# A change to a kernel

A Trainium2 kernel in raw Bass. Each change is traced through the code before it is run; then its result is given, and at the end why.

## The inputs

From the reference program:

~~~python
D_MODEL = 1024
BATCH = 1
SEQ = 1024
DEPTH = 1
HEAD_DIM = 64
MIX_WIDTH = D_MODEL
NSA_HEADS = (MIX_WIDTH // 2) // HEAD_DIM
NSA_KV_GROUPS = 2
NSA_GROUP_SIZE = NSA_HEADS // NSA_KV_GROUPS
NSA_WIDTH = NSA_HEADS * HEAD_DIM
NSA_KV_WIDTH = NSA_KV_GROUPS * HEAD_DIM
CMP_BLOCK = 32
CMP_STRIDE = 16
CMP_HIDDEN = 256
SEL_BLOCK = 64
SEL_TOPK = 16
SEL_FORCE = 1e4
WINDOW = 512
Q_BLOCK = 128
RWKV_HEADS = (MIX_WIDTH - NSA_WIDTH) // HEAD_DIM
RWKV_WIDTH = RWKV_HEADS * HEAD_DIM
DECAY_LORA = 64
AAA_LORA = 64
GATE_LORA = 128
RWKV_GN_EPS = 64e-5
D_FF = 2816
MEM_TOKENS = 256
MEM_HEADS = 4
MEM_HEAD_DIM = D_MODEL // MEM_HEADS
ROPE_THETA = 10000.0
NORM_EPS = 1e-6
NEG_INF = -1e30
NSA_SPLITS = (NSA_WIDTH,) + (NSA_KV_WIDTH,) * 6 + (3 * NSA_HEADS,)
RWKV_SPLITS = (RWKV_WIDTH,) * 3 + (DECAY_LORA, AAA_LORA, GATE_LORA)
NSA_COLS = sum(NSA_SPLITS)
RWKV_COLS = sum(RWKV_SPLITS)
IN_COLS = NSA_COLS + RWKV_COLS
kernel_name = 'hybrid_nsa_rwkv7_macaron_block'
~~~

The reference program's inputs, by name, type and shape:

~~~text
x: float32 [1, 1024, 1024]
mem: float32 [1, 256, 1024]
ffn1_pre_g: float32 [1, 1024]
ffn1_w_gate: float32 [1, 1024, 2816]
ffn1_w_up: float32 [1, 1024, 2816]
ffn1_w_down: float32 [1, 2816, 1024]
ffn1_post_g: float32 [1, 1024]
mix_pre_g: float32 [1, 1024]
w_in: float32 [1, 1024, 3096]
cmp_pe_k: float32 [1, 32, 64]
cmp_w1_k: float32 [1, 2048, 256]
cmp_w2_k: float32 [1, 256, 64]
cmp_pe_v: float32 [1, 32, 64]
cmp_w1_v: float32 [1, 2048, 256]
cmp_w2_v: float32 [1, 256, 64]
nsa_out_g: float32 [1, 512]
rwkv_mu: float32 [1, 1792]
rwkv_w0: float32 [1, 512]
rwkv_w2: float32 [1, 64, 512]
rwkv_a0: float32 [1, 512]
rwkv_a2: float32 [1, 64, 512]
rwkv_g2: float32 [1, 128, 512]
rwkv_k_k: float32 [1, 512]
rwkv_k_a: float32 [1, 512]
rwkv_r_k: float32 [1, 512]
rwkv_gn_g: float32 [1, 512]
rwkv_gn_b: float32 [1, 512]
w_out: float32 [1, 1024, 1024]
mix_post_g: float32 [1, 1024]
mem_pre_g: float32 [1, 1024]
mem_kv_g: float32 [1, 1024]
mem_wq: float32 [1, 1024, 1024]
mem_wk: float32 [1, 1024, 1024]
mem_wv: float32 [1, 1024, 1024]
mem_wo: float32 [1, 1024, 1024]
mem_post_g: float32 [1, 1024]
ffn2_pre_g: float32 [1, 1024]
ffn2_w_gate: float32 [1, 1024, 2816]
ffn2_w_up: float32 [1, 1024, 2816]
ffn2_w_down: float32 [1, 2816, 1024]
ffn2_post_g: float32 [1, 1024]
~~~

## The kernel

This version passes the check below. Parts that the changes do not touch are left out, as marked.

~~~python
from contextlib import ExitStack, contextmanager, nullcontext
import numpy as np
import concourse.bass as bass
from concourse import mybir
P = 128
F32 = mybir.dt.float32
F32R = mybir.dt.float32r
ALU = mybir.AluOpType
ACT = mybir.ActivationFunctionType
AX_X = mybir.AxisListType.X
D = 1024
T = 1024
KD = D // P
TT = T // P
# ... lines 15 to 21 left out
    def sem(self, name):
        self.taken.append(self.nc.alloc_semaphore(name=name))
        return self.taken[-1]
# ... lines 25 to 52 left out
def sbuf(nc, ctx, name, shape, dt=F32):
    PLACE[name] = (nc.sbuf_base + 31) // 32 * 32
    return ctx.enter_context(nc.sbuf_tensor(name, shape, dt))
def same_place(nc, name, of, shape, dt, skip=0):
    return nc.alloc_sbuf_tensor_at(name, shape, dt, offset=PLACE[of] + skip)
SBUF_TOP = 229344
def make_masks(nc):
    masks, at = {}, SBUF_TOP
    for name, width in (("mask_causal", T), ("m_gram", 2 * CH), ("m_low", CH), ("m_one", CH), ("m_lev", LEVELS * CH), ("eye", CH)):
# ... lines 62 to 65 left out
    tiles, at = {}, PLACE["fr_lg"]
    for name, shape, dt in (("kc", [P, 2, NB + 1], F32R), ("V0", [P, PAIRS, CH], F32), ("V1", [P, PAIRS, CH], F32), ("decay_x", [P, 2, NCH], F32),
                            ("cmp_mask", [P, TT, NB], F32), ("row_ok", [P, 1], F32)):
# ... lines 69 to 73 left out
    src = rv_dram[c * CH:(c + 1) * CH, :].rearrange("t (q p) -> t q p", p=P)
# ... lines 75 to 80 left out
def psum(nc, ctx, name, shape, dt=F32):
# ... lines 82 to 93 left out
    def event(e, eng, us, *after_, late=HOP):
        engine[e], takes[e], needs[e], lag[e] = eng, us, [x for x in after_ if x], late
# ... lines 96 to 203 left out
def ffn_products(core, tag, w_gate, w_up, w_down, kept_dram, hi, lo, y, consts, x_in, x_out, post_gain, spare, lo_name, work_name, half_done=None, first_gain=None,
# ... lines 205 to 208 left out
    PAIRS = F // (2 * P)
    LAST = PAIRS - 1
    before, after = first_gain is not None, next_gain is not None
# ... lines 212 to 216 left out
    with core.stage() as ctx:
# ... lines 218 to 341 left out
        def mm_through(q, chunk, half=1):
# ... lines 343 to 399 left out
        def row(v):
            return v.rearrange("(o n) -> o n", o=1).broadcast_to([P, D])
        @block.sync
        def _(sp):
# ... lines 404 to 436 left out
            if before:
                load_first(0)
                sp.dma_start(g_first, row(first_gain)).then_inc(first_gain_in, 16)
# ... lines 440 to 465 left out
            def load_b(k, chunk):
# ... lines 467 to 474 left out
                j, col = ((0, 0), (0, 1), (1, 1), (1, 0))[k]
# ... lines 476 to 502 left out
            for e in plan:
# ... lines 504 to 511 left out
                elif e[0] == "load_g":
                    sp.wait_ge(split_lo, split_at(LAST, S1))
                    sp.dma_start(g_post, row(post_gain)).then_inc(gains_in, 16)
                    if after:
                        sp.dma_start(g_next, row(next_gain)).then_inc(gains_in, 16)
# ... lines 517 to 538 left out
        def _(act):
# ... lines 540 to 665 left out
            def take(q, half):
                act.wait_ge(dn_mm, mm_through(q, SIX - 1, half))
# ... lines 668 to 670 left out
                nc.scalar.copy(result(0, 0, half) if q == 0 else result(1, 1, half), down_banks(q, half)).then_inc(dn_taken, 1)
# ... lines 672 to 725 left out
        def _(dve):
# ... lines 727 to 734 left out
            def first_sums():
                for h in range(2):
                    dve.wait_ge(first_prod[h], 2)
                nc.vector.tensor_tensor(c[:, 2, 1, :], part0[:, 0, :], part0[:, 1, :], ALU.add).then_inc(first_sum, 1)
# ... lines 739 to 747 left out
            def w_sums(i):
                dve.wait_ge(raw_in, i * 32 + BEGUN)
                nc.vector.tensor_tensor(s1, w_of(1, 0), w_of(1, 1), ALU.add).then_inc(summed_w, 1)
# ... lines 751 to 963 left out
            for e in plan:
# ... lines 965 to 989 left out
                elif e[0] == "half_gain":
                    dve.wait_ge(half_summed, 1)
                    nc.vector.tensor_scalar(half_stats[:, 1:2], half_stats[:, 0:1], 4.0 / D, NORM_EPS * 4, ALU.mult, ALU.add).then_inc(half_mean, 1)
# ... lines 993 to 997 left out
                elif e[0] == "scale" and halved(e[1]):
# ... lines 999 to 1003 left out
                    for h, gained in enumerate((y[:, t, 0:HALF], ps[:, 5, :])):
                        nc.vector.scalar_tensor_tensor(out=x_of(t)[:, half_at(h)], in0=gained, scalar=rstd, in1=x_of(t)[:, half_at(h)],
                                                       op0=ALU.mult, op1=ALU.add).then_inc(x_added, 1)
                elif e[0] == "scale":
# ... lines 1008 to 1015 left out
                    nc.vector.tensor_tensor(x_of(t), x_of(t), y[:, t, :], ALU.add).then_inc(x_added, 1)
# ... lines 1017 to 1199 left out
def shape_tables():
    half, NB = 32, 63
    inv = np.power(np.float32(10000.0), -np.arange(half, dtype=np.float32) / np.float32(half)).astype(np.float32)
    def angles(pos):
        ang = (pos.astype(np.float32)[None, :] * inv[:, None]).astype(np.float32)
        return np.cos(ang).astype(np.float32), np.sin(ang).astype(np.float32)
    c, s = angles(np.arange(T))
    cc, cs = angles(np.arange(NB) * 16 + 31)
    t = np.arange(P)
    neg = np.float32(-1e30)
    zero = np.zeros((P, T - P), np.float32)
    tok = np.arange(T).reshape(TT, P)
    cmp_ok = (np.arange(NB) * 16 + 31)[None, None, :] <= tok.T[:, :, None]
    return {
        "ident_": np.eye(P, dtype=np.float32),
        "cos_t": np.tile(c, (4, 1)),
        "sin_t": np.concatenate([-s, s, -s, s]),
        "ccos": np.tile(cc, (2, 2)),
        "csin": np.tile(np.concatenate([-cs, cs]), (1, 2)),
        "mask_causal": np.concatenate([zero, np.where(t[None, :] > t[:, None], neg, np.float32(0))], 1),
        "mask_window": np.concatenate([np.where(t[None, :] <= t[:, None], neg, np.float32(0)), zero[:, 0:3 * P],
                                       np.where(t[None, :] > t[:, None], neg, np.float32(0))], 1),
        "mask_cmp": np.where(cmp_ok, np.float32(0), neg).astype(np.float32),
        "mask_row_ok": (t >= 31).astype(np.float32)[:, None],
        **recurrence_tables(),
    }
CH = 64
NCH = T // CH
PAIRS = 4
RW = PAIRS * P
DH = 64
NB = 63
CMP_COL = 5 * P
LEVELS = 5
UNITS = TT * PAIRS
def key_blocks(u):
    i = u // PAIRS
    first = max(0, i - 4)
    return ([(1, b, b * P) for b in range(i + 1)] + [(2, first + m, m * P) for m in range(i + 1 - first)] +
            [(0, 0, CMP_COL)])
# ... lines 1240 to 1260 left out
def in_order(engine, takes, needs, lag=None, tiling=None):
    lag = lag or {}
    users = {e: [] for e in needs}
    for e, before in needs.items():
# ... lines 1265 to 1282 left out
    while any(ready.values()):
        at, eng = min((max(free[g], min(r.values())), g) for g, r in ready.items() if r)
        e = max((x for x, t in ready[eng].items() if t <= at), key=lambda x: rank[x] + STAY * (x in tiled and tiled[x] == now))
# ... lines 1286 to 1298 left out
def joint_plan():
    engine, takes, needs = {}, {}, {}
    def event(e, eng, us, *after):
        engine[e], takes[e], needs[e] = eng, us, [x for x in after if x]
    for s in range(4 * UNITS):
# ... lines 1304 to 1310 stand in the diff
    for n, (u, f) in enumerate(FILLS):
        m = len(turns(u)[f])
        event(("bank", n), "pe", 0.23 * m, ("scale", last_step(u, f)), n and ("copy", n - 1))
        event(("copy", n), "act" if n % 2 else "dve", 0.1 + 0.25 * m, ("bank", n), n >= 2 and ("values", n - 2))
# ... lines 1315 to 1325 left out
    for c in range(NCH):
        for n, name in enumerate(PRODUCTS):
# ... lines 1328 to 1352 left out
        event(("early_hi", part), "act", 0.0, ("mix_y", 2) if part else ("mix_o",), ("exp", 4 * UNITS - 1),
              ("out_of", NCH - 1, "wu"), ("early_hi", 0) if part else ("root_y", 2))
        event(("early_w", part), "dve", 0.0, ("out_of", NCH - 1, "s" if part else "gr"), part and ("early_w", 0))
# ... lines 1356 to 1363 stand in the diff
            [x[:, 3 * PAIRS:4 * PAIRS] for x in parts])
def rows_of(h):
    return slice(h * CH, (h + 1) * CH)
# ... lines 1367 to 1377 left out
    src = ops_dram[which].rearrange("(q p) t -> p q t", p=P)[:, :, c * CH:(c + 1) * CH]
# ... lines 1379 to 1383 left out
def load_across(sp, c, ARx, ops_dram, ops_in):
    for w, which in enumerate((0, 3)):
        src = ops_dram[which].rearrange("(q p) t -> p q t", p=P)[:, 2:4, c * CH:(c + 1) * CH]
        load_pairs(sp, ARx[c % 2][:, :, w, :], src, not crossed(c), ops_in[c % 2])
# ... lines 1388 to 1402 stand in the diff
                     ops, ops_in, keys_in, q_in, kv_stored, early, vectors, mix_in, gain_in, lead, begin, slab_in, w_hi, masks, masks_in, first, first_in):
    nc = core.nc
    ident, eps = consts["ident"], consts["eps"]
    SCALE = DH ** -0.5
# ... lines 1407 to 1414 stand in the diff
        win = sbuf(nc, ctx, f"{tag}_win", [P, 2, 2, CMP_COL + P])
        vs = sbuf(nc, ctx, f"{tag}_vs", [P, TT, P])
        sbuf(nc, ctx, f"{tag}_first", [P, 2, T])
        assert PLACE[f"{tag}_first"] == PLACE["fr_lg"]
        kc, V, decay_x, cmp_mask, row_ok = first["kc"], [first["V0"], first["V1"]], first["decay_x"], first["cmp_mask"], first["row_ok"]
# ... lines 1420 to 1423 left out
        den = sbuf(nc, ctx, f"{tag}_den", [P, 8, 2])
        rden = sbuf(nc, ctx, f"{tag}_rden", [P, 8, 2])
        coef = sbuf(nc, ctx, f"{tag}_coef", [P, 8, 2])
        probT = sbuf(nc, ctx, f"{tag}_probT", [P, 2, 4, P])
        o_sq = sbuf(nc, ctx, f"{tag}_o_sq", [P, PAIRS, P])
        window = sbuf(nc, ctx, f"{tag}_window", [P, 5 * P])
        s_ps = psum(nc, ctx, f"{tag}_s_ps", [P, T])
        t_ps = psum(nc, ctx, f"{tag}_t_ps", [P, 4, P])
        o_ps = psum(nc, ctx, f"{tag}_o_ps", [P, 4, P])
        def two(name, *shape):
            return [sbuf(nc, ctx, f"{tag}_{name}{j}", [P, PAIRS, *shape]) for j in range(2)]
        (AR, B, K), ARx = chunk_ops(ops), across_of(hi)
        GB, L = two("GB", 4, CH), two("L", CH)
        LTm = [sbuf(nc, ctx, f"{tag}_LTm{j}", [P, LEVELS, PAIRS, CH]) for j in range(2)]
        GK, AX = two("GK", 2, CH), two("AX", 2, CH)
        T0, YT = two("T0", CH), two("YT", 2, CH)
        WU, GR, M = two("WU", 2, CH), two("GR", 2, CH), two("M", CH)
# ... lines 1441 to 1446 stand in the diff
        padded = core.sem(f"{tag}_padded")
        causal_in, gram_in, low_in, levels_in, eye_in = masks_in
# ... lines 1449 to 1454 stand in the diff
        inverted = core.sem(f"{tag}_inverted")
        weighted = core.sem(f"{tag}_weighted")
        scaled = core.sem(f"{tag}_scaled")
# ... lines 1458 to 1475 left out
        def numbered(names):
            return {name: k + 1 for k, name in enumerate(names)}
# ... lines 1478 to 1483 left out
        def over_pairs(tile):
            return tile.unsqueeze(1).broadcast_to([P, PAIRS, CH])
        def result(j, at, width=CH):
            return ps[j][:].rearrange("p b (x c) -> p b x c", x=2)[:, :, :, at * CH:at * CH + width]
# ... lines 1488 to 1491 left out
        def all_pairs(mask):
            n = mask.shape[-1]
            return mask.unsqueeze(1).unsqueeze(1).broadcast_to([P, 2, 2, n])
# ... lines 1495 to 1498 left out
        def chunk(c):
            return slice(c * CH, (c + 1) * CH)
        def rows(h):
            return slice(h * CH, (h + 1) * CH)
        def of_tile(i):
            return slice(i * P, (i + 1) * P)
        @block.sync
        def _(sp):
            begin(sp)
            for dst, src in ((vs, v_tok[0]), (vw, v_tok[1])):
                sp.dma_start(dst[:], src.rearrange("(t p) c -> p t c", p=P)).then_inc(values_in, 16)
            sp.wait_ge(padded, 3)
# ... lines 1511 to 1521 stand in the diff
                        sp.wait_ge(products[j], through(pn, c, name))
                        load_across(sp, c + 2, ARx, ops_dram, ops_in)
                        for which in range(3):
# ... lines 1525 to 1532 left out
        @block.gpsimd
        def _(pool):
            nc.gpsimd.memset(M[0][:], 0.0).then_inc(zeroed, 1)
# ... lines 1536 to 1541 stand in the diff
                nc.gpsimd.tensor_tensor(out, in0, in1, how).then_inc(by_pool[j], 1)
            def levels(c):
                j = c % 2
                for lv in range(1, LEVELS):
                    op(j, LTm[j][:, lv], GB[j][:, :, 0, :], over_pairs(m_lev[:, lv, :]), ALU.mult)
            for e in plan:
# ... lines 1548 to 1551 left out
                if e[0] == "fold":
# ... lines 1553 to 1556 left out
                    nc.gpsimd.tensor_tensor(o_sq[:, 0, :], o_sq[:, 0, :], o_sq[:, u % PAIRS, :], ALU.add).then_inc(folded, 1)
                if e[0] == "masked":
# ... lines 1559 to 1563 left out
                    op(j, T0[j][:], T0[j][:], over_pairs(eye[:]), ALU.add)
# ... lines 1565 to 1570 left out
        def _(pe):
            def score(s):
                u, k = s // 4, s % 4
                i, pair = u // PAIRS, u % PAIRS
                head, g = 2 * pair + k % 2, pair // 2
                if s % 8 == 0:
# ... lines 1577 to 1601 stand in the diff
                pe.wait_ge(scaled, steps_through(last_step(u, f)))
                if n:
                    pe.wait_ge(copied[(n - 1) % 2], (n - 1) // 2 + 1)
                for m, (br, blk, col) in enumerate(turns(u)[f]):
                    for h in range(2):
                        src = (sel if br == 1 else win)[:, u % 2, h, col:col + P]
                        mm = nc.tensor.transpose(t_ps[:, 2 * m + h, :], src, ident[:])
                mm.then_inc(flipped, 1)
            def values(n):
# ... lines 1611 to 1619 left out
                for m, (br, blk, col) in enumerate(blocks):
# ... lines 1621 to 1631 left out
            def recur(c, name):
# ... lines 1633 to 1639 left out
                def at(p, r, block, width=CH):
                    return ps[j][rows(r), p // 2, (p % 2 * 4 + block) * CH:(p % 2 * 4 + block) * CH + width]
                corners = [(p, r, 1 - r if p >= 2 and name not in STRAIGHT else r) for p in (0, 2, 1, 3) for r in range(2)]
                def group(*parts):
                    for block, lhsT_of, rhs_of, width in parts:
                        for p, r, to in corners:
                            mm = nc.tensor.matmul(at(p, to, block, width), lhsT_of(p)[rows(r)], rhs_of(p)[rows(r)], start=True, stop=True)
# ... lines 1647 to 1651 left out
                def sum_of(*terms):
                    for n in range(2):
                        for x_, (lhsT_of, rhs_of) in enumerate(terms):
# ... lines 1655 to 1723 left out
            for e in plan:
                if e[0] == "score":
                    score(e[1])
# ... lines 1727 to 1746 left out
        def _(act):
            def exps(s):
                u, k, i, cols, slot = step_of(s)
                act.wait_ge(biased, steps_through(s))
                nc.scalar.activation(slot[:, 0:cols], slot[:, 0:cols], ACT.Exp, bias=bias[:, s % 8, 1:2], scale=-1.0,
                                     accum_out=den[:, s % 8, 1:2]).then_inc(exped, 1)
                if k >= 2:
                    at = slot[:, CMP_COL:CMP_COL + NB]
# ... lines 1755 to 1829 left out
        def _(dve):
            def bias_of(s):
                u, k, i, cols, slot = step_of(s)
                dve.wait_ge(scored, s + 1)
                if u >= 2:
# ... lines 1835 to 1841 stand in the diff
                    nc.vector.tensor_tensor_reduce(slot[:, at], s_ps[:, at], cmp_mask[:, i, :], -SCALE, FAR, ALU.add,
                                                   ALU.min, bias[:, s % 8, 0:1]).then_inc(biased, 1)
            def scale(s):
                u, k, i, cols, slot = step_of(s)
                head = u % PAIRS * 2 + k % 2
                dve.wait_ge(exped, steps_through(s))
                of = slice(1, 2) if k < 2 else slice(0, 2)
                gate_of = gates[:, i, head * 3 + 1:head * 3 + 2] if k < 2 else gates[:, i, head * 3:head * 3 + 3:2]
# ... lines 1850 to 1857 left out
                nc.vector.tensor_scalar(slot[:, 0:cols], slot[:, 0:cols], coef[:, s % 8, 1:2], None, ALU.mult).then_inc(scaled, 1)
                if k >= 2:
                    at = slot[:, CMP_COL:CMP_COL + NB]
                    nc.vector.tensor_scalar(at, at, coef[:, s % 8, 0:1], None, ALU.mult).then_inc(scaled, 1)
            def recur(c, name):
# ... lines 1863 to 1875 left out
                elif name == "tf":
                    op(by_bank(YT[j][:, :, 1, :]), result(j, 0), by_bank(YT[j][:, :, 1, :]), ALU.add)
                elif name[0] == "t":
                    op(by_bank(T0[j][:]), result(j, 0), by_bank(T0[j][:]), ALU.add)
                elif name == "gr":
                    if c == 0:
                        dve.wait_ge(eye_in, 16)
                    op(by_bank(GR[j][:, :, 0, :]), result(j, 0), by_bank(AR[j][:, :, 1, :]), ALU.add)
                    op(by_bank(GR[j][:, :, 1, :]), result(j, 1), all_pairs(eye[:]), ALU.add)
                else:
# ... lines 1886 to 1889 left out
                    nc.vector.tensor_tensor(by_bank(M[1 - j][:]), result(j, 0), by_bank(end_decay[:, :, c:c + 1].broadcast_to([P, PAIRS, CH])),
                                            ALU.mult).then_inc(state, 1)
            for e in plan:
                if e[0] == "max":
                    if e[1] == 0:
                        dve.wait_ge(causal_in, 16)
                    elif e[1] == 2:
                        dve.wait_ge(first_masks_in, 32)
                        dve.wait_ge(padded, 3)
# ... lines 1899 to 1921 left out
                elif e[0] == "mix_y":
# ... lines 1923 to 1929 left out
                    other, how = ((y_var[:, :, 0:QW], ALU.mult), (gate0, ALU.mult), (bonus0, ALU.add))[step]
# ... lines 1931 to 1937 left out
MIXED, PROJECTED, CHUNKS = 14, 25, 41
SLOTS = (1, 0, 2, 3, 4, 5, 6, 7, 1, 0, 2, 3, 4, 5, 6, 7)
def front_chunks():
    kinds, cols = [], []
    for kind, p, z_chunk in [("lora", 0, 12), ("gate", 0, 13)] + [(n, p, PAIRS * at + p) for p in range(PAIRS) for n, at in (("k", 1), ("r", 0), ("v", 2))]:
        kinds.append((kind, p))
        cols.append(10 * P + 24 + z_chunk * P)
    for kind, n, chunk in [("cmp", 0, 4), ("cmp", 1, 5), ("rot", 0, 6), ("mixers", 0, 10), ("rot", 1, 8), ("val", 0, 7), ("rot", 2, 0), ("val", 1, 9),
                           ("rot", 3, 1), ("rot", 4, 2), ("rot", 5, 3)]:
        kinds.append((kind, n))
        cols.append(chunk * P)
    for kind in ("memv", "memk"):
        for n in range(KD):
            kinds.append((kind, n))
            cols.append(n * P)
    return kinds, cols
# ... lines 1954 to 1960 left out
def front_plan():
    engine, takes, needs, lag = {}, {}, {}, {}
    at = {kind: c for c, kind in enumerate(KINDS)}
    def event(e, eng, us, *after, late=HOP):
        engine[e], takes[e], needs[e], lag[e] = eng, us, [x for x in after if x], late
# ... lines 1966 to 1970 left out
    def used(c):
        kind, n = KINDS[c]
        return {"cmp": ("spread", n), "rot": ("rlo", n), "val": ("turn", PAIRS + n), "mixers": ("turn", PAIRS + 2)}[kind]
    for c, (kind, p) in enumerate(KINDS):
# ... lines 1975 to 2064 left out
    for n in range(2):
        event(("lead", "across", n), "sp", 2.7, ("mm", PROJECTED - 1, 1), n and ("lead", "across", 0))
        event(("lead", "keys", n), "sp", 2.7, ("mm", PROJECTED - 1, 1), ("store_rot", n), ("lead", "across", n))
        event(("lead", "queries", n), "sp", 2.7, ("store_rot", 4), ("store_rot", 5), ("lead", "keys", 1), n and ("lead", "queries", 0))
    event(("tables",), "sp", 2 * ISSUE, ("res", 3), late=5.0)
    for n in range(6):
        event(("swap", n), "sp", 4 * ISSUE, ("evac", at[("rot", n)]), *([("rot", n - 2)] if n >= 2 else [("store_ops", 3), ("bsum", 3, 1)]), late=4.0)
        for step in range(2):
            event(("turning", n, step), "dve", 1.25, ("swap", n), ("tables",), ("turning", n, 0) if step else n and ("rot", n - 1), n == 3 and ("mlo", 1))
        event(("rot", n), "dve", 1.25, ("turning", n, 1))
        event(("rhi", n), "act", 1.2, ("rot", n), n and ("rhi", n - 1), *([("store_rot", n - 2)] if n >= 2 else [("store_ops", 3), ("cum", 3, 1)]))
# ... lines 2076 to 2078 left out
def project_and_prepare(core, tag, a, hi, lo, consts, gates, end_decay, rot_hi, rot_lo, v_tok, rv_tok, kc_hi_out, kc_lo_out, vc_out,
# ... lines 2080 to 2083 left out
    at = {kind: c for c, kind in enumerate(KINDS)}
    DH, G, NB, HID, ST = 64, 2, 63, 256, 16
    NC = G * NB
    RANKS, SMALL = 16 * 6, 16 * 6
    with core.stage() as ctx:
# ... lines 2089 to 2113 left out
        kc = sbuf(nc, ctx, f"{tag}_kc", [DH, 2, NC])
# ... lines 2115 to 2131 left out
        first = make_first_tiles(nc)
# ... lines 2133 to 2167 left out
        def raw_of(c):
            slot = SLOTS[c - PROJECTED] if c >= PROJECTED else c % 2
# ... lines 2170 to 2192 left out
        def _(sp):
            def load_first(c):
# ... lines 2195 to 2201 left out
                elif c == PROJECTED + 8:
                    sp.wait_ge(c_stored, 48)
                    for w, kcd in enumerate((kc_hi_out, kc_lo_out)):
                        sp.dma_start(first["kc"][rows_of(w), :, 0:NB].bitcast(F32), kcd.rearrange("d (g n) -> d g n", g=2)).then_inc(kc_in, 16)
# ... lines 2206 to 2208 left out
                elif c == PROJECTED + 2:
                    for name, mask in (("cmp_mask", "mask_cmp"), ("row_ok", "mask_row_ok")):
                        sp.dma_start(first[name][:], a[mask]).then_inc(first_masks_in, 16)
# ... lines 2212 to 2237 left out
            def load_small():
# ... lines 2239 to 2241 left out
                sp.dma_start(w0, a["rwkv_w0"].rearrange("(o n) -> o n", o=1).broadcast_to([P, RW])).then_inc(ranks_in, 16)
# ... lines 2243 to 2247 left out
            def load_compression():
                for s, name in enumerate("kv"):
                    with nc.allow_non_contiguous_dma("position table per feature"):
                        for par in range(2):
                            src = a[f"cmp_pe_{name}"].rearrange("(j two) d -> two d j", two=2)
                            sp.dma_start(c_pos[par * DH:(par + 1) * DH, s, :], src[par]).then_inc(c_small, 16)
# ... lines 2254 to 2261 left out
            for e in plan:
# ... lines 2263 to 2307 left out
                elif e[0] == "spread":
# ... lines 2309 to 2315 left out
                    for par in range(2):
                        for g in range(G):
                            sp.dma_start(c_kv[par * DH:(par + 1) * DH, g, 0:T - par], xr[g * DH:(g + 1) * DH, s % 3, par:T]).then_inc(spread_in[s], 16)
# ... lines 2319 to 2326 left out
                elif e[0] == "load_mem":
# ... lines 2328 to 2332 left out
                    sp.dma_start(g_mem, a["mem_kv_g"].rearrange("(o n) -> o n", o=1).broadcast_to([P, D])).then_inc(mem_in, 16)
# ... lines 2334 to 2353 left out
                elif e[0] == "store_rot":
                    n = e[1]
                    row = 4 * P + n * P if n < 2 else (n - 2) * P
                    sp.wait_ge(hi_rotated, n + 1)
                    sp.wait_ge(lo_rotated, n + 1)
                    sp.dma_start(rot_hi[row:row + P, :], r_hi[:, n % 2, :]).then_inc(rot_stored[n % 2], 16)
                    sp.dma_start(rot_lo[row:row + P, :], r_lo[:, n % 2, :]).then_inc(rot_stored[n % 2], 16)
# ... lines 2361 to 2373 left out
        def _(pe):
            def mm_half(c, h):
# ... lines 2376 to 2381 left out
                b, cols = c % 2, of_half(h)
# ... lines 2383 to 2505 left out
        def _(act):
# ... lines 2507 to 2532 left out
            for e in plan:
# ... lines 2534 to 2654 left out
                elif e[0] == "rhi":
# ... lines 2656 to 2663 left out
                    nc.scalar.copy(r_hi[:, n % 2, :].bitcast(F32R), home(at[("rot", n)])).then_inc(hi_rotated, 1)
        @block.vector
        def _(dve):
            dve.wait_ge(mu_in, 16)
            nc.vector.tensor_scalar(mu[:, 1, :], mu[:, 0, :], -1.0, 1.0, ALU.mult, ALU.add).then_inc(vec_step, 1)
            def first_steps():
                dve.wait_ge(ranks_in, RANKS)
                dve.wait_ge(small_in, SMALL)
                nc.vector.tensor_scalar(one_ka[:], vecs[:, 2, :], -1.0, 1.0, ALU.mult, ALU.add).then_inc(vec_step, 1)
                nc.vector.tensor_tensor(rk_sum[:], vecs[:, 3, :].unsqueeze(2).broadcast_to([P, PAIRS, P]),
                                        pairsum.unsqueeze(1).broadcast_to([P, PAIRS, P]), ALU.mult).then_inc(vec_step, 1)
                dve.wait_ge(vec_step, 3)
            for e in plan:
                if e[0] == "zadd":
# ... lines 2678 to 2681 left out
                    nc.vector.tensor_tensor(tiles, tiles, w0[:, of_tile(p)].unsqueeze(1).broadcast_to([P, TT, P]), ALU.add).then_inc(raised, 1)
# ... lines 2683 to 2688 left out
                elif e[0] == "mix":
# ... lines 2690 to 2692 left out
                    nc.vector.scalar_tensor_tensor(out=home(c)[:, 1:T], in0=dense_ps[:, c % 2, 0:T - 1], scalar=mu[:, 0, z_chunk:z_chunk + 1],
                                                   in1=home(c)[:, 1:T], op0=ALU.mult, op1=ALU.add).then_inc(mixed, 1)
# ... lines 2695 to 2711 left out
                elif e[0] == "un":
# ... lines 2713 to 2717 left out
                    nc.vector.tensor_scalar(u, rate, vecs[:, 2, p:p + 1], one_ka[:, p:p + 1], ALU.mult, ALU.add).then_inc(grown, 1)
# ... lines 2719 to 2751 left out
                elif e[0] == "vmean":
# ... lines 2753 to 2756 left out
                    nc.vector.reduce_sum(v_sum[:], vt[:, n % 2].rearrange("p t (h d) -> p t h d", d=DH), axis=AX_X).then_inc(v_summed, 1)
                elif e[0] == "vcenter":
# ... lines 2759 to 2762 left out
                    nc.vector.scalar_tensor_tensor(out=heads, in0=sums, scalar=-1.0 / DH, in1=heads, op0=ALU.mult, op1=ALU.add).then_inc(v_centered, 1)
# ... lines 2764 to 2770 left out
                elif e[0] == "bfin":
# ... lines 2772 to 2775 left out
                    nc.vector.scalar_tensor_tensor(out=v, in0=v, scalar=vecs[:, 5, p:p + 1], in1=g_of, op0=ALU.add, op1=ALU.mult).then_inc(bonus_done, 1)
                elif e[0] == "gather":
# ... lines 2778 to 2786 left out
                    for late in range(2):
                        js = slice(late * ST // 2, (late + 1) * ST // 2)
                        for g in range(G):
                            src = c_kv[:, g, :].rearrange("p (b j) -> p j b", j=ST)[:, 0:ST:2, late:late + NB]
                            pos = c_pos[:, s, js].unsqueeze(2).broadcast_to([P, ST // 2, NB])
                            nc.vector.tensor_tensor(c_blocks[:, js, g * NB:(g + 1) * NB], src, pos, ALU.add).then_inc(gathered, 1)
                elif e[0] == "cfin":
                    dve.wait_ge(out_mm, e[1] + 1)
                    if e[1] == 0:
                        nc.vector.tensor_tensor(kc[:], half_ps[0][0:DH, 0:2 * NC].rearrange("p (q n) -> p q n", q=2), c_tab[:], ALU.mult).then_inc(kc_step, 1)
                        dve.wait_ge(kc_step, 1)
                        nc.vector.tensor_tensor(kc[:, 0, :], kc[:, 0, :], kc[:, 1, :], ALU.add).then_inc(kc_step, 1)
                        dve.wait_ge(kc_step, 2)
                        nc.vector.tensor_copy(kc_parts[:, 0, :].bitcast(F32R), kc[:, 0, :]).then_inc(kc_step, 1)
                        dve.wait_ge(kc_step, 3)
                        nc.vector.tensor_tensor(kc_parts[:, 1, :].bitcast(F32R), kc[:, 0, :], kc_parts[:, 0, :], ALU.subtract).then_inc(kc_step, 1)
                    else:
                        nc.vector.tensor_copy(vc[:], half_ps[1][0:NB, 0:P].rearrange("p (g d) -> p g d", g=G)).then_inc(vc_done, 1)
# ... lines 2805 to 2813 left out
                elif e[0] == "rot":
# ... lines 2815 to 2817 left out
                    nc.vector.tensor_tensor(x, x, xs[:, n % 2, :], ALU.add).then_inc(rotated, 1)
                elif e[0] == "rlo":
# ... lines 2820 to 2827 left out
                    nc.vector.tensor_tensor(r_lo[:, n % 2, :].bitcast(F32R), home(at[("rot", n)]), r_hi[:, n % 2, :], ALU.subtract).then_inc(lo_rotated, 1)
# ... lines 2829 to 2852 left out
MH, MD, MT = 4, 256, 256
HIGH_FIRST = 2
def tail_plan():
    engine, takes, needs, lag = {}, {}, {}, {}
    def event(e, eng, us, *after, late=HOP):
        engine[e], takes[e], needs[e], lag[e] = eng, us, [x for x in after if x], late
# ... lines 2859 to 2938 left out
    for s in range(32):
        half, b, i = s // 16, s // 4 % 4, s % 4
# ... lines 2941 to 2947 left out
        before = s >= 4 and i == 0 and ("values", (s - 4) // 16, (s - 4) // 4 % 4 * 2 + 1)
        event(("copy_p", s), "act", 0.5, ("turn_p", s), before)
    for half in range(2):
# ... lines 2951 to 2959 left out
def memory_tail(core, tag, a, oT, o_ms, yT, y_var, arena, gate_dram, bonus_dram, x1, x2, x3, km, vm, hi, lo, y, consts,
# ... lines 2961 to 2964 left out
    SCALE = MD ** -0.5
    weights = [a["w_out"], a["mem_wq"], a["mem_wo"]]
    sources, results = (x1, x2), (x2, x3)
    with core.stage() as ctx:
# ... lines 2969 to 3028 left out
        def _(sp):
            for e in plan:
# ... lines 3031 to 3042 left out
                elif e[0] == "load_x":
                    r, t = e[1], e[2]
                    n = TT * r + t
                    if n == 0:
                        sp.wait_ge(unvaried, QUARTERS - 1)
                        sp.dma_start(rows[:, 0, :], a["mix_post_g"].rearrange("(o n) -> o n", o=1).broadcast_to([P, D])).then_inc(rows_in, 16)
# ... lines 3049 to 3053 left out
                    if n == TT:
                        sp.wait_ge(scaled_y, TT)
                        sp.dma_start(rows[:, 0, :], a["mem_post_g"].rearrange("(o n) -> o n", o=1).broadcast_to([P, D])).then_inc(gains2_in, 16)
                    sp.dma_start(x[n % 3], sources[r][of_tile(t), :]).then_inc(x_in[n % 3], 16)
                    if n == 1:
# ... lines 3059 to 3061 left out
                        sp.dma_start(rows[:, 1, :], a["ffn2_pre_g"].rearrange("(o n) -> o n", o=1).broadcast_to([P, D])).then_inc(gains2_in, 16)
# ... lines 3063 to 3073 left out
        def _(pe):
            def high(k, b):
                nc.tensor.matmul(bank(0, b), hi[:, k, of_tile(b // 2)], w_hi[:, k, half_of(b % 2)], start=(k == 0), stop=False)
            def dense(n, k, b):
# ... lines 3078 to 3092 left out
                else:
                    tokens, cols = of_tile(2 * i + b // 2), half_of(b % 2)
# ... lines 3095 to 3117 left out
            def score(st):
                half, b, i = st // 16, st // 4 % 4, st % 4
# ... lines 3120 to 3138 left out
            def values(half, c):
                pe.wait_ge(copied, half * 16 + c // 2 * 4 + 4)
                if half or c:
                    pe.wait_ge(o_lo, 8 * half + c)
# ... lines 3143 to 3196 left out
        def _(act):
# ... lines 3198 to 3202 left out
            for e in plan:
# ... lines 3204 to 3262 left out
                elif e[0] == "exp":
# ... lines 3264 to 3267 left out
                    nc.scalar.activation(prob[:, st % 2, :], pair_ps[:, st % 2, 0:MT], ACT.Exp, bias=bias[:, st % 2:st % 2 + 1],
                                         scale=SCALE, accum_out=den[:, st % 2:st % 2 + 1]).then_inc(exped, 1)
# ... lines 3270 to 3275 left out
                elif e[0] == "o_hi":
                    half, c = e[1], e[2]
                    act.wait_ge(valued, 8 * half + c + 1)
                    nc.scalar.copy(hi[:, c, half_of(half)], o_ps[:]).then_inc(o_hi, 1)
        @block.vector
        def _(dve):
# ... lines 3282 to 3285 left out
            for e in plan:
# ... lines 3287 to 3293 left out
                elif e[0] == "mix_y":
# ... lines 3295 to 3304 left out
                    else:
                        dve.wait_ge(mix_step, 2 * n - 1)
                        nc.vector.tensor_tensor(part, part, bonus[n % 2], ALU.add).then_inc(mix_step, 1)
                elif e[0] == "mix_lo":
                    part, n = e[1], e[2]
                    chunks = slice(part * PAIRS, (part + 1) * PAIRS)
# ... lines 3311 to 3342 left out
                elif e[0] == "scale_y":
# ... lines 3344 to 3354 left out
                    nc.vector.tensor_tensor(x[n % 3], x[n % 3], y_of(r, t), ALU.add).then_inc(added, 1)
# ... lines 3356 to 3364 left out
                elif e[0] == "split_lo":
                    r, t = e[1], e[2]
                    n = TT * r + t
                    for h in range(2):
                        dve.wait_ge(hi_done, 2 * n + h + 1)
                        at = (slice(None), slice(4 * h, 4 * h + 4), of_tile(t))
                        nc.vector.tensor_tensor(lo[at], pair_ps[:, h, :].rearrange("p (c t) -> p c t", c=4), hi[at].bitcast(F32),
                                                ALU.subtract).then_inc(lo_done, 1)
                elif e[0] == "max":
# ... lines 3374 to 3377 left out
                    nc.vector.tensor_scalar(bias[:, st % 2:st % 2 + 1], top[:, st % 2:st % 2 + 1], -SCALE, None, ALU.mult).then_inc(biased, 1)
# ... lines 3379 to 3384 left out
                elif e[0] == "o_lo":
                    half, c = e[1], e[2]
                    dve.wait_ge(o_hi, 8 * half + c + 1)
                    nc.vector.tensor_tensor(lo[:, c, half_of(half)], o_ps[:], hi[:, c, half_of(half)].bitcast(F32), ALU.subtract).then_inc(o_lo, 1)
    return [([t[:] for t in w], [b[:] for b in banks]) for w, banks in zip(pair_w, pair_banks)]
def block_kernel(nc, a, out):
    f = {n: (v[0] if len(v.shape) > 1 and v.shape[0] == 1 else v) for n, v in a.items()}
    def scratch(name, shape):
        return nc.dram_tensor(name, shape, F32, kind="Internal").ap()
    x0, mem, dst = f["x"], f["mem"], out[0]
    x1, x2, x3 = scratch("x1", (T, D)), scratch("x2", (T, D)), scratch("x3", (T, D))
    rot_hi = nc.dram_tensor("rot_hi", (6 * P, T), F32, kind="Internal").ap()
    rot_lo = nc.dram_tensor("rot_lo", (6 * P, T), F32, kind="Internal").ap()
# ... lines 3398 to 3406 left out
    core = Core(nc)
    with ExitStack() as ctx:
# ... lines 3409 to 3412 left out
        with ExitStack() as mixer:
# ... lines 3414 to 3418 left out
            chunk_in, ops_in, q_in, mix_in = (core.lasting(*n) for n in (("chunk_in", 2), ("ops_in", 2), ("q_in", 3), ("mix_in", 2)))
            slab_in, (keys_in, gain_in, g_pre_in, pair_in, kv_stored) = core.lasting("slab_in", 4), core.lasting("early_in", 5)
            masks, masks_in = make_masks(nc), core.lasting("masks_in", 5)
            first_in = core.lasting("first_in", 5)
            def load_masks(sp):
                causal_in, gram_in, low_in, levels_in, eye_in = masks_in
                for name, loaded in (("mask_causal", causal_in), ("m_gram", gram_in), ("m_low", low_in), ("m_one", levels_in),
                                     ("m_lev", levels_in), ("eye", eye_in)):
                    shape = f[name].shape
                    src = f[name].rearrange("p w c -> p (w c)") if len(shape) == 3 else f[name]
# ... lines 3429 to 3433 left out
            def first_keys(sp, kind, n):
                if kind == "op":
                    c, which = n // 4, n % 4
                    load_op(sp, c, which, ops, ops_dram, ops_in)
                elif kind == "across":
                    load_across(sp, n, across_of(hi), ops_dram, ops_in)
# ... lines 3440 to 3446 stand in the diff
                for n, src in enumerate((gate_y, bonus_y)):
                    sp.dma_start(kv0[:, n, :].rearrange("p (q t) -> p q t", q=PAIRS),
                                 src.rearrange("(q p) t -> p q t", p=P)[:, :, 0:QW]).then_inc(mix_in[0], 16)
# ... lines 3450 to 3456 left out
            def first_pair(sp):
                for n, w in enumerate((f["ffn2_w_gate"], f["ffn2_w_up"])):
                    sp.dma_start(early[:, n], w.rearrange("(k p) n -> p k n", p=P)[:, :, 0:2 * P]).then_inc(pair_in, 16)
            with ExitStack() as outer:
# ... lines 3461 to 3465 left out
                first = project_and_prepare(core, "fr", f, hi, lo, consts, gates, end_decay, rot_hi, rot_lo, v_tok, rv_tok, kc_hi, kc_lo, vc,
# ... lines 3467 to 3474 left out
            attend_and_recur(core, "ar", rot_hi, rot_lo, kc_hi, kc_lo, v_tok, vc, gates,
                             ops_dram, rv_tok, end_decay, consts, f, hi, oT, o_ms, yT, y_var, ops, ops_in, keys_in, q_in, kv_stored, early, vectors, mix_in, gain_in, first_mix, store_last_keys, slab_in, w_hi, masks=masks, masks_in=masks_in, first=first, first_in=first_in)
# ... lines 3477 to 3489 left out
def kernel(**inputs):
# ... lines 3491 to 3497 left out
    a = {n[3:]: nc.dram_tensor(n, v.shape, _mybir.dt.from_np(v.dtype), kind="ExternalInput").ap()
# ... lines 3499 to 3503 left out
~~~

## The check

Each version is built for the chip and then run in the instruction-level simulator with its race detector on. The run must end, and the outputs must be finite and agree with the reference within bounds. A version can fail by a data race, a semaphore race, a deadlock, NaN or inf, wrong values, a read of memory that it has not written, or a refusal by the build. The simulator fills memory that was never written with NaN and refuses most reads of bytes that still belong to an earlier tile.

## Change 1, to the kernel above

~~~diff
--- before.py
+++ after.py
@@ -1304,7 +1304,7 @@
         u, k = s // 4, s % 4
         n = u // PAIRS + 1 if k < 2 else min(u // PAIRS + 1, 5)
         us, extra = 0.001 * n * P, 0.2 * (k >= 2)
-        event(("score", s), "pe", 0.113 * n + 0.1 + extra, s and ("max", s - 1))
+        event(("score", s), "pe", 0.113 * n + 0.1, s and ("max", s - 1))
         event(("max", s), "dve", 0.25 + 1.1 * us + extra, ("score", s), u >= 2 and ("bank", FIRST_FILL[u - 1] - 1))
         event(("exp", s), "act", 0.4 + us + 2 * extra, ("max", s), s and ("exp", s - 1))
         event(("scale", s), "dve", 0.4 + 0.65 * us + extra, ("exp", s), s and ("scale", s - 1))
@@ -1356,8 +1356,10 @@
     def tiling(e):
         return e[0] == "values" and "columns" or e[0] == "rw" and (e[2] != "var" or not crossed(e[1])) and "corners" or "whole"
     return in_order(engine, takes, needs, tiling=tiling)
-def queries_of(hi):
-    return hi[:, 4:7, :].rearrange("p r (w h t) -> p r w h t", w=2, h=4)
+def window_keys(hi):
+    return hi[:, 2:5, :].rearrange("p r t -> p (r t)").rearrange("p (g b x) -> p g b x", g=2, b=TT)
+def queries_of(ring, n):
+    return ring[n].rearrange("p (w h t) -> p w h t", w=2, h=4)
 def chunk_ops(ops):
     parts = [ops[:, j, :].rearrange("p (x c) -> p x c", c=CH) for j in range(2)]
     return ([x[:, 0:2 * PAIRS].rearrange("p (q w) c -> p q w c", w=2) for x in parts], [x[:, 2 * PAIRS:3 * PAIRS] for x in parts],
@@ -1388,15 +1390,17 @@
 def across_of(hi):
     part = hi[:, 7, :].bitcast(F32).rearrange("p (j x) -> p j x", j=2)
     return [part[:, j, 0:4 * CH].rearrange("p (q w c) -> p q w c", q=2, w=2) for j in range(2)]
-def load_queries(sp, g, hi, rot_hi, rot_lo, q_in):
+def load_queries(sp, g, ring, rot_hi, rot_lo, q_in):
     for w, rot in enumerate((rot_hi, rot_lo)):
         src = rot[g % 2 * 4 * DH:(g % 2 + 1) * 4 * DH, g // 2 * P:(g // 2 + 1) * P].rearrange("(h d) t -> d h t", d=DH)
         for half in range(2):
-            sp.dma_start(queries_of(hi)[half * CH:(half + 1) * CH, g % 3, w].bitcast(F32), src).then_inc(q_in[g % 3], 16)
+            sp.dma_start(queries_of(ring, g % 3)[half * CH:(half + 1) * CH, w].bitcast(F32), src).then_inc(q_in[g % 3], 16)
 def load_keys(sp, w, rot, hi, keys_in):
-    for n, row in enumerate((4 * P, 5 * P)):
-        src = rot[row:row + 2 * DH, :].rearrange("(g d) t -> d g t", d=DH)
-        sp.dma_start(hi[w * CH:(w + 1) * CH, 2 * n:2 * n + 2, :].bitcast(F32), src).then_inc(keys_in, 16)
+    src = rot[4 * P:4 * P + 2 * DH, :].rearrange("(g d) t -> d g t", d=DH)
+    sp.dma_start(hi[w * CH:(w + 1) * CH, 0:2, :].bitcast(F32), src).then_inc(keys_in, 16)
+    for g in range(2):
+        src = rot[5 * P + g * DH:5 * P + (g + 1) * DH, :].rearrange("d (b x) -> d b x", x=P)
+        sp.dma_start(window_keys(hi)[w * CH:(w + 1) * CH, g, :, 0:P].bitcast(F32), src).then_inc(keys_in, 16)
 FIRST_W_AT = 178912
 def attend_and_recur(core, tag, rot_hi, rot_lo, kc_hi_dram, kc_lo_dram, v_tok, vc_dram, gates,
                      ops_dram, rv_dram, end_decay, consts, a, hi, oT, o_ms, yT, y_var,
@@ -1407,8 +1411,7 @@
     FAR = 3e38
     plan = joint_plan()
     with core.stage() as ctx:
-        ks, kw = hi[:, 0:2, :], hi[:, 2:4, :]
-        q = queries_of(hi)
+        ks, kw = hi[:, 0:2, :], window_keys(hi)
         sel = sbuf(nc, ctx, f"{tag}_sel", [P, 2, 2, T])
         causal, m_low, m_one, eye = (masks[n] for n in ("mask_causal", "m_low", "m_one", "eye"))
         m_gram, m_lev = (masks[n][:].rearrange("p (w c) -> p w c", c=CH) for n in ("m_gram", "m_lev"))
@@ -1441,6 +1444,7 @@
         ysq = two("ysq", CH)
         mean_pair = sbuf(nc, ctx, f"{tag}_mean_pair", [P, P])
         mean_all = sbuf(nc, ctx, f"{tag}_mean_all", [P, P])
+        ring = [hi[:, 5, :], hi[:, 6, :], sbuf(nc, ctx, f"{tag}_third_q", [P, T], F32R)[:]]
         ps = [psum(nc, ctx, f"{tag}_ps{j}", [P, 2, HALF]) for j in range(2)]
         kc_in, decay_in, first_masks_in, *V_in = first_in
         values_in = core.sem(f"{tag}_values_in")
@@ -1449,6 +1453,7 @@
         means_in, window_in, table_in = (core.sem(f"{tag}_{n}_in") for n in ("means", "window", "table"))
         zeroed = core.sem(f"{tag}_zeroed")
         decay_set = core.sem(f"{tag}_decay_set")
+        keys_joined = core.sem(f"{tag}_keys_joined")
         scored = core.sem(f"{tag}_scored")
         biased = core.sem(f"{tag}_biased")
         exped = core.sem(f"{tag}_exped")
@@ -1511,11 +1516,11 @@
             sp.dma_start(vc[0:NB, :], vc_dram).then_inc(values_in, 16)
             for dst, name, loaded in ((mean_pair, "mean_pair", means_in), (mean_all, "mean_all", means_in), (window, "mask_window", window_in)):
                 sp.dma_start(dst[:], a[name]).then_inc(loaded, 16)
-            load_queries(sp, 2, hi, rot_hi, rot_lo, q_in)
+            load_queries(sp, 2, ring, rot_hi, rot_lo, q_in)
             for e in plan:
                 if e[0] == "score" and e[1] % 8 == 7 and e[1] // 8 + 3 < 2 * TT:
                     sp.wait_ge(scored, e[1] + 1)
-                    load_queries(sp, e[1] // 8 + 3, hi, rot_hi, rot_lo, q_in)
+                    load_queries(sp, e[1] // 8 + 3, ring, rot_hi, rot_lo, q_in)
                 if e[0] == "rw" and e[1] + 2 < NCH and e[2] in ("ax", "s", "out"):
                     c, j, name = e[1], e[1] % 2, e[2]
                     if name == "ax":
@@ -1536,6 +1541,11 @@
             nc.gpsimd.memset(win[:, :, :, CMP_COL:CMP_COL + P], 0.0).then_inc(padded, 1)
             nc.gpsimd.memset(kc[:, :, NB:NB + 1].bitcast(F32), 0.0).then_inc(padded, 1)
             nc.gpsimd.memset(vc[:], 0.0).then_inc(padded, 1)
+            pool.wait_ge(kc_in, 32)
+            pool.wait_ge(padded, 3)
+            for some in (slice(0, 1), slice(1, TT)):
+                nc.gpsimd.tensor_copy(kw[:, :, some, P:P + NB + 1], kc[:].unsqueeze(2).broadcast_to(
+                    [P, 2, some.stop - some.start, NB + 1])).then_inc(keys_joined, 1)
             pool.wait_ge(levels_in, 32)
             pool.wait_ge(eye_in, 16)
             def op(j, out, in0, in1, how):
@@ -1577,25 +1587,26 @@
                     n = s // 8
                     pe.wait_ge(q_in[n % 3], 64 * (n // 3 + 1))
                 if s == 0:
-                    pe.wait_ge(keys_in, 64)
+                    pe.wait_ge(keys_in, 96)
                 elif s == 2:
-                    pe.wait_ge(kc_in, 32)
-                    pe.wait_ge(padded, 3)
+                    pe.wait_ge(keys_joined, 1)
+                elif s == 4 * PAIRS + 2:
+                    pe.wait_ge(keys_joined, 2)
                 if s:
                     pe.wait_ge(biased, steps_through(s - 1))
-                ring = u // 2 % 3
+                q = queries_of(ring, u // 2 % 3)
                 if k < 2:
-                    parts = [(ks, 0, i + 1, 0)]
+                    parts = [(m * P, ks[:, g, m * P:min(m + 4, i + 1) * P]) for m in range(0, i + 1, 4)]
                 else:
                     first = max(0, i - 4)
-                    parts = [(kw, first, i + 1 - first, 0), (kc, 0, 0, CMP_COL)]
-                for key, first, n, col in parts:
-                    for m in range(0, max(n, 1), 4):
-                        width = min(4, n - m) * P if n else NB + 1
-                        at = s_ps[:, col + m * P:col + m * P + width]
-                        keys = key[:, g, (first + m) * P:(first + m) * P + width]
-                        nc.tensor.matmul(at, q[:, ring, 0, head % 4, :], keys, start=True, stop=False)
-                        mm = nc.tensor.matmul(at, q[:, ring, 1, head % 4, :], keys, start=False, stop=True)
+                    parts = [(CMP_COL - P, kw[:, g, i, :])]
+                    if i:
+                        parts.insert(0, (CMP_COL - (i + 1 - first) * P, kw[:, g, first:i, 0:P]))
+                for col, keys in parts:
+                    width = int(np.prod(keys.shape[1:]))
+                    at = s_ps[:, col:col + width]
+                    nc.tensor.matmul(at, q[:, 0, head % 4, :], keys, start=True, stop=False)
+                    mm = nc.tensor.matmul(at, q[:, 1, head % 4, :], keys, start=False, stop=True)
                 mm.then_inc(scored, 1)
             def turn_probs(n):
                 u, f = FILLS[n]
@@ -1835,7 +1846,8 @@
                     dve.wait_ge(flipped, FIRST_FILL[u - 1])
                 mask = window[:] if k >= 2 and i >= 4 else causal[:, T - cols:T]
                 nc.vector.memset(gate[:], 0.0)
-                nc.vector.tensor_tensor_reduce(slot[:, 0:cols], s_ps[:, 0:cols], mask, -SCALE, FAR, ALU.add,
+                from_ = 0 if k < 2 else CMP_COL - cols
+                nc.vector.tensor_tensor_reduce(slot[:, 0:cols], s_ps[:, from_:from_ + cols], mask, -SCALE, FAR, ALU.add,
                                                ALU.min, bias[:, s % 8, 1:2]).then_inc(biased, 1)
                 if k >= 2:
                     at = slice(CMP_COL, CMP_COL + NB)
@@ -3440,7 +3452,7 @@
                 elif kind == "keys":
                     load_keys(sp, n, (rot_hi, rot_lo)[n], hi, keys_in)
                 elif kind == "queries":
-                    load_queries(sp, n, hi, rot_hi, rot_lo, q_in)
+                    load_queries(sp, n, [hi[:, 5, :], hi[:, 6, :]], rot_hi, rot_lo, q_in)
             def first_mix(sp):
                 sp.wait_ge(kv_stored, 16 * (KD + 1))
                 kv0, raw01 = early_parts(early)
~~~

### Trace

1. The hunks in order:
 - `joint_plan`: the PE cost of `("score", s)` loses `extra`.
 - `window_keys(hi)` is new over `hi[:, 2:5]`; `queries_of(ring, n)` now takes a list.
 - `load_queries` writes `ring[g % 3]`. `load_keys` issues three DMAs per `w` instead of two.
 - `attend_and_recur`: `kw` is now 4-D, and the outer `q` is gone. `ring` is two `hi` rows plus the new SBUF tile `third_q`, [P, 1024] F32R. `keys_joined` is a new semaphore.
 - SP passes `ring`.
 - Pool gains two waits and two copies of `kc` into `kw[..., P:P+NB+1]`.
 - PE `score` has new waits, and its parts place window scores against CMP_COL in `s_ps`.
 - DVE `bias_of` reads `s_ps` from `from_`.
 - `first_keys` passes a two-entry list.

2. Plan cost. Only a duration changes; the `needs` edges stay. Any order that `in_order` produces still respects them, and scores stay in `s` order through `("max", s - 1)`. The two new waits are on Pool's joins. Those sit before Pool's plan loop and wait only on `kc_in` (front-stage DMAs) and `padded` (Pool's own three memsets). No path leads back to a score.

3. Geometry of `hi`. Rows 2 to 4 give 3*1024 = 3072 columns = 2 * 8 * 192. Block b of group g starts at 1536g + 192b, with 128 window-key columns and then 64 compressed-key columns (NB + 1 = 64). Selected keys use rows 0 and 1, queries rows 5 and 6, and `across_of` row 7. These regions are disjoint.

4. Key DMAs. For each `w`: one DMA of [64, 2, 1024] into rows 0 and 1, then for g = 0, 1 a source [64, 8, 128] into `window_keys(hi)[.., g, :, 0:P]`, also [64, 8, 128]. That is 3 * 16 * 2 = 96, which matches `pe.wait_ge(keys_in, 96)`. Only the full total is awaited, so intermediate completions do not matter.

5. When is `hi[:, 4]` overwritten? It was formerly a query row, filled by the queries lead. Now the keys lead writes it, after `("mm", PROJECTED - 1, 1)`. The same lead already overwrites rows 0 to 3, and the across lead row 7, on that condition. Row 6 is now written in the front stage by queries lead 1; previously SP filled it at the start of attend. Whether a memory-token operand lives in row 6 is in left-out lines. The printed leads already overwrote every other row of `hi` there, so no printed line shows a reader.

6. Queries. `ring[n]` viewed as (w 2, h 4, t 128) is 1024 columns. The destination `[half rows, w]` is [64, 4, 128], equal to the source. For g = 0 and 1 the lead's list has two entries, and g % 3 is 0 or 1, so the index is legal. g = 2 goes to `third_q` from attend's SP. Each group has 4 DMAs = 64, matching `64 * (n // 3 + 1)`. Trip e = 7: SP waits `scored` 8, then loads g = 3 into row 5, last read by score 7. Trip e = 103: g = 15 goes to slot 0, last read by g = 12 (scores 96 to 103). Each reload follows its last reader.

7. Space. `third_q` adds 4096 bytes per partition, allocated after `mean_all`, so `PLACE[f"{tag}_first"] == PLACE["fr_lg"]` is untouched. Masks occupy 4096 + 512 + 256 + 256 + 1280 + 256 = 6656 bytes, from 222688 to 229344. The stack's base and several tiles are left out, so neither the total nor a meeting with `FIRST_W_AT` can be formed.

8. Pool copies. For `slice(0, 1)` the output is [P, 2, 1, 64] and the input `kc[:].unsqueeze(2)` is broadcast to the same shape. For `slice(1, 8)` it is [P, 2, 7, 64]. Partition plus three free dims fit the 4-D form, and both operands are SBUF F32R. Does the copy read a stale pad? The Trainium skill's GPSIMD page says consecutive Pool instructions are no barrier between cores; `pool.wait_ge(padded, 3)` waits for completion, and `kc_in` 32 covers both DMA halves. The destination bytes (columns 128 to 191 of each block) are not those the key DMAs write.

9. Removed PE waits. `kc_in` 32 and `padded` 3 at s = 2 also covered later PE reads of `win` padding. Pool increments `keys_joined` only after both waits, so `pe.wait_ge(keys_joined, 1)` carries them. DVE keeps its own `padded` wait. Scores with i = 0 and k >= 2 read block 0 only, made by the first copy. The first i = 1 window score is u = 4, k = 2: s = 18 = 4 * PAIRS + 2, where `keys_joined` 2 is awaited. A first copy of both groups followed by a second on one FIFO engine gives 1 and then 2.

10. PE score, k < 2. i = 0: one part, column 0, width 128. i = 7: parts at 0 and 512, width 512 each. Each stays in one bank.

11. PE score, k >= 2. The last part is always at 640 - 128 = 512, width 192, ending at 704 inside bank 1. i = 1: an earlier part at 640 - 256 = 384, width 128, ends at 512. i = 4: first = 0, column 0, width 512. i = 7: first = 3, column 0, width 512. Does a `start=True` wipe another open group's bits? The PSUM page makes the region a whole 2 KiB bank; the two groups sit in banks 0 and 1, and each is closed before the next begins. The diagonal part's 64 compressed scores land at 640 to 703, where the DVE reads `at` = 640 to 702.

12. Operand form. The moving operand is now [P, n, 128] with n up to 4, step 192, against a flat output of n*128 columns. Stepping stays inside the partition and inside the tensor, with at most 512 columns. Element order is block then column, agreeing with the output.

13. DVE. `from_ = CMP_COL - cols`: i = 0 reads 512:640, i = 3 reads 128:640, i >= 4 reads 0:640. These are exactly the columns written, oldest block first, so `causal[:, T - cols:T]` and the window mask line up. `slot[:, 0:cols]` keeps its layout, so `key_blocks` columns still fit. Reading PSUM before the next score writes is guarded by `biased`.

14. Tail of the stage. `early_hi` needs the last `exp`, hence the last score, hence both copies and all query loads. Its overwrite of `hi` is ordered behind the new readers and writers.

15. Weighing. No printed line leads to a failure. The riskiest new access is PE's read of joined compressed keys in `kw[:, g, i, :]`, closed by `keys_joined` 1 at s = 2 and 2 at s = 18. What remains open is the unseen space for `third_q` and the unseen users of `hi[:, 6]` late in the front stage. The forecast is that the version will pass.

Verdict before the run: it passes the check (chance of passing: 77 in 100).

### Result

The version passed the check. It also gave the right result on a Trainium2 chip.

## Why change 1 passed

A near version failed with a data race:

~~~text
RaceCondition: Single-core race (core 0)
READ(ar_GB1) without proper synchronization with prior op WRITE(mt_wh_6872) which is DVE instruction #1935, but this READ is only synchronized with DVE instructions through #1933.
Prior Instruction I-17199 : DVE TensorCopy wait:S[ar_products1]>=146 out=[dt.float32r@mt_wh_6872_set:[[8192, 128], [1, 1024]]] in=[dt.float32@early_set+2048:[[4096, 128], [1, 1024]]] 
Current Instruction I-13994 :  PE Matmult out=[dt.float32@ar_ps1_set+66048:[[1024, 64], [1, 64]]] in=[dt.float32@first_V1_3636_set+128:[[256, 64], [1, 64]], dt.float32@ar_GB1_set+704:[[1024, 64], [1, 64]]] start_tensor_calc=True stop_tensor_calc=False tile_size=(64, 64) tile_position=(0, 64) 
~~~

From that version to this one:

~~~diff
--- before.py
+++ after.py
@@ -1431,5 +1431,4 @@
         o_sq = sbuf(nc, ctx, f"{tag}_o_sq", [P, PAIRS, P])
         window = sbuf(nc, ctx, f"{tag}_window", [P, 5 * P])
-        ring = [hi[:, 5, :], hi[:, 6, :], sbuf(nc, ctx, f"{tag}_third_q", [P, T], F32R)[:]]
         s_ps = psum(nc, ctx, f"{tag}_s_ps", [P, T])
         t_ps = psum(nc, ctx, f"{tag}_t_ps", [P, 4, P])
@@ -1446,4 +1445,5 @@
         mean_pair = sbuf(nc, ctx, f"{tag}_mean_pair", [P, P])
         mean_all = sbuf(nc, ctx, f"{tag}_mean_all", [P, P])
+        ring = [hi[:, 5, :], hi[:, 6, :], sbuf(nc, ctx, f"{tag}_third_q", [P, T], F32R)[:]]
         ps = [psum(nc, ctx, f"{tag}_ps{j}", [P, 2, HALF]) for j in range(2)]
         kc_in, decay_in, first_masks_in, *V_in = first_in
~~~

The place that could break most easily is SBUF placement. `third_q` adds 1024 x 4 = 4096 bytes per partition. In the near version it stood before `two("GB", 4, CH)`, so `GB`, `L`, `LTm` and the tiles after them moved up 4096 bytes.

The message names the pair. The DVE copy into `mt_wh_6872` waits for `ar_products1` >= 146 and writes 1024 columns, 4096 bytes. PE reads `ar_GB1` from element 704 with nothing ordering the two. The copy is likely `early_w`, whose plan entry needs `("out_of", NCH - 1, "gr")` or `"s"`, so a later product may still read `GB1`. Such an early write is safe only over tiles whose last reader is ordered before it, as the awaited product does for the readers it covers.

Here `ring` comes after `mean_all`, and only PSUM follows in the printed lines. `GB1` keeps its old address. If the overlap is by byte, the 256 bytes of that read then start below the copy's 4096, since the shift equals the copy's length.

From `GB1`'s start, the printed shapes put `third_q` 44032 bytes up. With `mt_wh` at `FIRST_W_AT` (inferred) and 32768 bytes long, it ends at 211680. The reported overlap puts `third_q` above 215776, clear of it.

The trace in hindsight. The forecast was right. Step 7 came closest: it placed `third_q` "after `mean_all`" and named `FIRST_W_AT`. It drew from this only the unchanged `fr_lg` assertion, and did not ask which tiles an earlier allocation would move. Step 14 checked `early_hi` but not `early_w`, which has no `exp` among its needs. Step 15 named `keys_joined` as the riskiest access; that is sound, but the near run broke on placement.



Steps 5 and 7 rested on left-out lines. The pass settles both doubts for the simulator: room for `third_q`, and the users of `hi[:, 6]`. The chip run gave the right result as well.

To carry over. When a change adds an SBUF tile to a stack that a fixed-address early write overlays, list the tiles allocated after it, and check that each one's last reader is still covered by the wait of the write it now meets.
